# A change to a kernel

A Trainium2 kernel in raw Bass. Each change is traced through the code before it is run; then its result is given, and at the end why.

## The inputs

From the reference program:

~~~python
D_MODEL = 1024
BATCH = 1
SEQ = 1024
DEPTH = 1
CHUNK = 64
HEAD_DIM = 64
ATT_HEADS = (D_MODEL // 2) // HEAD_DIM
ATT_KV_HEADS = ATT_HEADS // 4
ATT_GROUP = ATT_HEADS // ATT_KV_HEADS
WINDOW = 128
WINDOW_CHUNKS = WINDOW // CHUNK
RWKV_HEADS = (D_MODEL // 2) // HEAD_DIM
ATT_WIDTH = ATT_HEADS * HEAD_DIM
KV_WIDTH = ATT_KV_HEADS * HEAD_DIM
RWKV_WIDTH = RWKV_HEADS * HEAD_DIM
MIX_WIDTH = ATT_WIDTH + RWKV_WIDTH
DECAY_LORA = 64
AAA_LORA = 64
GATE_LORA = 128
ATT_PROJ = ATT_WIDTH + 2 * KV_WIDTH
RWKV_PROJ = 3 * RWKV_WIDTH + DECAY_LORA + AAA_LORA + GATE_LORA
IN_PROJ = ATT_PROJ + RWKV_PROJ
ATT_SPLITS = [ATT_WIDTH, ATT_WIDTH + KV_WIDTH]
RWKV_SPLITS = [RWKV_WIDTH, 2 * RWKV_WIDTH, 3 * RWKV_WIDTH,
               3 * RWKV_WIDTH + DECAY_LORA, 3 * RWKV_WIDTH + DECAY_LORA + AAA_LORA]
D_FF = 2816
CONV_WIDTH = 3
NORM_EPS = 1e-6
GN_EPS = HEAD_DIM * 1e-5
kernel_name = "hymba_swa_sink_rwkv7_convglu_sandwich"
_drawn_inputs = setup_inputs
def setup_inputs(seed: int = 0) -> dict:
    key = jax.random.key(seed)
    ks = jax.random.split(key, 24)
    L = DEPTH
    nrm = lambda k, shape, scale: jax.random.normal(k, shape, jnp.float32) * scale
    gain = lambda k, n: 1.0 + nrm(k, (L, n), 0.02)
    return {
        "x": nrm(ks[0], (BATCH, SEQ, D_MODEL), 1.0),
        "norm_mix_pre": gain(ks[1], D_MODEL),
        "w_in": nrm(ks[2], (L, D_MODEL, IN_PROJ), D_MODEL ** -0.5),
        "attn_sinks": nrm(ks[3], (L, ATT_HEADS), 0.5),
        "rwkv_mu": jax.random.uniform(ks[4], (L, RWKV_PROJ), jnp.float32, 0.0, 1.0),
        "rwkv_w0": jax.random.uniform(ks[5], (L, RWKV_WIDTH), jnp.float32, -5.0, 1.0),
        "rwkv_w_w2": nrm(ks[6], (L, DECAY_LORA, RWKV_WIDTH), DECAY_LORA ** -0.5),
        "rwkv_a0": nrm(ks[7], (L, RWKV_WIDTH), 0.1),
        "rwkv_w_a2": nrm(ks[8], (L, AAA_LORA, RWKV_WIDTH), AAA_LORA ** -0.5),
        "rwkv_w_g2": nrm(ks[9], (L, GATE_LORA, RWKV_WIDTH), GATE_LORA ** -0.5),
        "rwkv_k_k": 0.85 + nrm(ks[10], (L, RWKV_WIDTH), 0.05),
        "rwkv_k_a": 1.0 + nrm(ks[11], (L, RWKV_WIDTH), 0.05),
        "rwkv_r_k": nrm(ks[12], (L, RWKV_HEADS, HEAD_DIM), 0.1),
        "rwkv_ln_w": gain(ks[13], RWKV_WIDTH),
        "rwkv_ln_b": nrm(ks[14], (L, RWKV_WIDTH), 0.01),
        "w_out": nrm(ks[15], (L, MIX_WIDTH, D_MODEL), MIX_WIDTH ** -0.5),
        "norm_mix_post": gain(ks[16], D_MODEL),
        "norm_ffn_pre": gain(ks[17], D_MODEL),
        "ffn_w_up": nrm(ks[18], (L, D_MODEL, 2 * D_FF), D_MODEL ** -0.5),
        "ffn_conv_w": nrm(ks[19], (L, CONV_WIDTH, 2 * D_FF), CONV_WIDTH ** -0.5),
        "ffn_conv_b": nrm(ks[20], (L, 2 * D_FF), 0.01),
        "ffn_w_down": nrm(ks[21], (L, D_FF, D_MODEL), D_FF ** -0.5),
        "norm_ffn_post": gain(ks[22], D_MODEL),
    }
def setup_inputs(seed=0):
    import zlib
    import numpy as np
    out = dict(_drawn_inputs(seed))
    spreads = {}
    factors = {'attn_sinks': 3.284,
     'rwkv_ln_w': 3.805,
     'rwkv_ln_b': 7.996,
     'norm_mix_post': 3.477,
     'norm_ffn_pre': 3.439,
     'ffn_conv_b': 6.858,
     'norm_ffn_post': 4.904}
    for name, (base, spread) in spreads.items():
        noise = np.random.default_rng([zlib.crc32(name.encode()), seed]).standard_normal(out[name].shape)
        drawn = base * np.exp(spread * noise) if base else spread * noise
        out[name] = __import__('jax').numpy.asarray(drawn.astype(out[name].dtype))
    for name, factor in factors.items():
        out[name] = (out[name] * factor).astype(out[name].dtype)
    return out
~~~

## The kernel

This version passes the check below. Parts that the changes do not touch are left out, as marked.

~~~python
from contextlib import ExitStack
import numpy as np
import concourse.bass as bass
from concourse import mybir
P = 128
D, SEQ, HALF, FF = 1024, 1024, 512, 2816
HALVES, NT = SEQ // HALF, HALF // P
KT = D // P
CH, HD, HEADS, NP = 64, 64, 8, 4
PJ = FF // P
WIN = 3 * CH
LEVELS = (1, 2, 4, 8, 16, 32)
RAWS, SPLITS = 4, 2
DECAY = float(np.exp(-0.5))
EPS, GN_EPS = 1e-6, HD * 1e-5
# ... lines 16 to 26 left out
    def after(self, name, it=0):
        return self.base + self.names.index(name) + 1 + it * len(self.names)
    def end(self):
        return self.base + len(self.names) * self.times
    def step(self, name):
        assert self.names[self.at % len(self.names)] == name, (self.names[self.at % len(self.names)], name)
        self.at += 1
        return 1
def norm_steps():
    pe = [f"tr{i}_{b}" for i in range(NT) for b in range(2)]
    act = [f"sq{i}" for i in range(NT)] + ["root"] + [f"hi{i}_{b}" for i in range(NT) for b in range(2)]
    vec = ["ms", "rstd", "xs0"] + [n for i in range(NT) for n in ([f"xs{i + 1}"] if i < 3 else []) + [f"lo{i}_0", f"lo{i}_1"]]
# ... lines 39 to 41 left out
def loop_steps(more, gated):
    g0, g1, g2 = gate_steps(gated)
    lv = [[f"Y{v}_0", f"Y{v}_1"] for v in range(7)]
    tt = [[f"TT{v}_0", f"TT{v}_1"] for v in range(7)]
    tr = [[f"T{v}_0", f"T{v}_1"] for v in range(7)]
    pe = (["G0", "G1", "trA", "trV"] + lv[1] + ["sc0", "sc1", "trK", "MKA0"] + tr[1]
          + lv[2] + ["sc2"] + tt[2] + ["sc3", "MKA1"] + tr[2]
          + lv[3] + ["MRB0"] + tt[3] + ["trB"] + (["gp"] if gated else []) + tr[3]
          + lv[4] + ["MRB1"] + tt[4] + ["PT0"] + tr[4]
          + lv[5] + ["MRK0"] + tt[5] + ["PT1", "MRK1"] + tr[5]
          + lv[6] + ["X1"] + tt[6] + ["PT2", "PT3", "Z", "TAT", "bonus",
# ... lines 53 to 58 left out
    vec = (["RT", "wend", "G0", "G1", "Y1_0", "TT1_0", "Y1_1", "TT1_1", "sb0", "sb1", "MKA0", "mx0", "mx1"]
           + lv[2] + ["sb2"] + tt[2] + ["mx2", "sb3", "mx3", "m", "nm", "sd", "MKA1"] + g0
           + lv[3] + ["MRB0"] + tt[3] + g1 + lv[4] + ["MRB1"] + tt[4] + lv[5] + ["MRK0"] + tt[5] + g2 + ["MRK1", "den", "rden"]
           + lv[6] + tt[6] + (["Lp"] if more else []) + ["bon", "Ha", "PV"]
# ... lines 63 to 65 left out
def plan(sems):
    npe, nact, nvec = norm_steps()
    units = [f"u{u}" for u in range(20)]
# ... lines 69 to 71 left out
    phases = {
        "norm": (npe, nact + first, nvec, [], 1),
        "rkv": (units[:4], both, shift, units[:4], 3),
        "lora": (units[:4], ["s0", "e0", "sq0", "s1", "e1", "sq1", "s2", "e2", "th", "sq2", "s3", "sq3", "e3", "sg"],
                 shift[:8] + [f"kr{p}" for p in range(NP)], units[:4], 1),
        "q": (["ss", "w0", "a0", "vt"] + [f"{k}{p}" for p in range(1, NP) for k in "wa"] + [f"bc{p}" for p in range(NP)]
              + units[:4],
              ["root", "w_0", "a_0", "vt"] + [f"{k}{p}" for p in range(1, NP) for k in ("w_", "a_")]
# ... lines 80 to 82 left out
              units[:4] + ["zp"], 1),
# ... lines 84 to 93 left out
        "out": (units[:8], [f"s{u}" for u in range(5)] + [f"qa{i}" for i in range(NT)] + ["s5", "s6", "s7"],
                [], units[:8], 1),
        "post": (npe, [f"qb{i}" for i in range(NT)] + ["proot", "sq0", "root0", "sq1", "root1", "hi0_0", "hi0_1",
                       "sq2", "root2", "sq3", "root3"] + [f"hi{i}_{b}" for i in range(1, NT) for b in range(2)],
                 ["ss", "pms", "prstd", "ma0", "mb0", "h0", "ma1", "mb1", "ma2", "mb2", "h2", "ms0", "rstd0", "xs0",
                  "ma3", "mb3", "h3", "ms1", "rstd1", "xs1", "lo0_0", "lo0_1", "ms2", "rstd2", "xs2",
                  "ms3", "rstd3", "xs3", "lo1_0", "lo1_1", "lo2_0", "lo2_1", "lo3_0", "lo3_1"],
                 ["h1"], 1),
        "up": (units[:4], ["s0", "eg0", "s1", "ev0", "ge0", "s2", "eg1", "s3", "ev1", "ge1"],
               [f"{k}{n}" for n in range(2) for k in
# ... lines 104 to 112 stand in the diff
    early = {"norm": ([], [], [], [], 1),
             "down0": (units[:5] + [n for i in range(NT) for n in [f"tr{i}_0", f"tr{i}_1", f"u{5 + i}"]] + units[9:11],
# ... lines 115 to 128 stand in the diff
                s = Steps(sems[eng], names, base[eng], row[4])
                base[eng] = s.end()
                half[name][eng] = s
        halves.append(half)
    return halves, list(phases)
def build(nc, a, out):
    with ExitStack() as ctx:
        def sem(name):
            return ctx.enter_context(nc.semaphore(name))
        lo_end = (nc.sbuf_base + 31) // 32 * 32
        cursor = [lo_end]
        def sb(name, shape, dt=F32, at=None):
            size = int(np.prod(shape[1:])) * 4
            where = cursor[0] if at is None else at
            t = nc.alloc_sbuf_tensor_at("s_" + name, list(shape), dt, offset=where)
# ... lines 144 to 146 left out
        bank = [ctx.enter_context(nc.psum_tensor(f"bank{b}", [P, 512], F32)) for b in range(8)]
# ... lines 148 to 157 left out
        kT = sb("kT", [P, P + HALF])
        vA = sb("vA", [P, NT + 1, P])
        gain = sb("gain", [P, D])
        small = sb("small", [P, 64])
# ... lines 162 to 164 left out
        raw = [sb(f"raw{n}", [P, D]) for n in range(RAWS)]
        whi = [sb(f"whi{n}", [P, D], F32R) for n in range(SPLITS)]
        wlo = [sb(f"wlo{n}", [P, D], F32R) for n in range(SPLITS)]
        xhi_at = cursor[0]
        xhi = sb("xhi", [P, KT, HALF], F32R)
        xlo = sb("xlo", [P, KT, HALF], F32R)
# ... lines 171 to 178 left out
        sg = sb("sg", [P, HALF])
# ... lines 180 to 186 left out
        wa = sb("wa", [P, HALF])
        gd = sb("gd", [P, HALF])
        vT = sb("vT", [P, HALF])
        th = sb("th", [HD, HALF])
        shr = [sb(f"shr{n}", [P, 1 + HALF]) for n in range(2)]
        shd = sb("shd", [P, HALF])
        rn = sb("rn", [8, 3, HALF])
        sq = [sb(f"sq{p}", [P, HALF]) for p in range(NP)]
# ... lines 195 to 218 left out
        ghi = sb("ghi", [P, PJ, HALF], F32R)
        glo = sb("glo", [P, PJ, HALF], F32R)
        hres = sb("hres", [P, NT, D])
        fo_at = cursor[0]
        cr = [[sb(f"cr{n}{m}", [P, 2 + HALF]) for m in range(2)] for n in range(2)]
        cc = [[sb(f"cc{n}{m}", [P, HALF]) for m in range(2)] for n in range(2)]
        gl = sb("gl", [P, HALF])
        endF = cursor[0]
        xt_at = free
        xn = nc.alloc_sbuf_tensor_at("s_xn", [P, NT, D], F32, offset=xt_at)
# ... lines 229 to 235 stand in the diff
        const_in, mix_in = sem("const_in"), sem("mix_in")
        w_in_ = [sem(f"w_raw{n}") for n in range(RAWS)]
        x_in = [sem(f"x_in{i}") for i in range(NT)]
        gain_in, h_in, y_out = sem("gain_in"), sem("h_in"), sem("y_out")
        halves, order = plan(sems)
        pe_steps, act_steps, vec_steps, pool_steps = (sems[n] for n in ("pe", "act", "vec", "pool"))
        def after(hf, phase, eng, name, it=0):
            return halves[hf][phase][eng].after(name, it)
        def tile_pass(ph, t):
            return t - 1 if ph == "mix" else 0
        def tile_counts(hf, ph, t):
            def done(eng, name):
                return after(hf, ph, eng, name, tile_pass(ph, t))
            def last(eng, name):
# ... lines 250 to 252 left out
            return done, last
# ... lines 254 to 257 left out
            def after(self, name):
                return self.steps.after(name, self.it)
        def begin(e, hf, phase, me):
# ... lines 261 to 265 left out
            e.wait_ge(pool_steps, steps["pool"].base)
# ... lines 267 to 270 left out
        UNITS = {"rkv": (4, 3), "lora": (4, 1), "q": (4, 1), "out": (8, 1), "up": (4, PJ // 2), "down0": (11, 1), "down1": (11, 1)}
# ... lines 272 to 277 left out
        for hf in range(HALVES):
# ... lines 279 to 282 left out
        def landed(hf, ph, u, it=0):
# ... lines 284 to 297 left out
        def hi_done(hf, ph, u, it):
# ... lines 299 to 302 left out
            where, name, last = {"rkv": ("norm", u, 0), "lora": ("rkv", u + 2, 2), "q": ("lora", u + 2, 0),
                                 "out": ("gate", u, 0), "up": ("out", u + 6, 0),
                                 "down0": ("up", u + 2, PJ // 2 - 1), "down1": ("down0", u + 9, 0)}[ph]
            if ph == "rkv" and hf:
                return after(hf - 1, "down1", "act", f"s{u + 9}")
            return after(hf, where, "act", f"s{name}", last)
        def split_hi(e, hf, ph, u, it, st, name):
# ... lines 310 to 313 left out
            e.activation(whi[u % SPLITS][:], raw[u % RAWS][:], ACT.Copy).then_inc(act_steps, st.step(name))
        def split_lo(e, hf, ph, u, it):
            e.wait_ge(act_steps, hi_done(hf, ph, u, it))
            e.tensor_tensor(wlo[u % SPLITS][:], raw[u % RAWS][:], whi[u % SPLITS][:].bitcast(F32),
                            ALU.subtract).then_inc(pool_steps, halves[hf][ph]["pool"].step(f"u{u}"))
        block = ctx.enter_context(nc.Block())
        @block.sync
        def _(e):
            def load(hf, ph, u, it, src, dst=None):
                used = slot_before(hf, ph, u, it, RAWS)
                if used:
                    e.wait_ge(pool_steps, after(used[0], used[1], "pool", f"u{used[2]}", used[3]))
# ... lines 326 to 331 left out
            def x_tiles(hf):
                for i in range(NT):
                    e.dma_start(xr[:, i, :], xrow[:, hf * NT + i, :]).then_inc(x_in[i], 16)
                e.dma_start(gain[:], a["g_mix_pre"]).then_inc(gain_in, 16)
# ... lines 336 to 342 left out
            for hf in range(HALVES):
# ... lines 344 to 349 left out
                before = halves[hf - 1]["last"] if hf else halves[hf]["norm"]
# ... lines 351 to 363 left out
                e.dma_start(gain[:], a["g_mix_post"]).then_inc(gain_in, 16)
                for u in range(8):
                    if u == 6:
# ... lines 367 to 369 left out
                        e.wait_ge(pool_steps, halves[hf]["gate"]["pool"].end())
                        for i in range(NT):
                            e.dma_start(hres[:, i, :], xrow[:, hf * NT + i, :]).then_inc(h_in, 16)
# ... lines 373 to 382 left out
                for n in range(2):
                    for u in range(11):
                        if u == 5 and n == 0 and hf + 1 < HALVES:
                            e.wait_ge(vec_steps, halves[hf]["up"]["vec"].end())
                            e.wait_ge(act_steps, halves[hf]["up"]["act"].end())
                            x_tiles(hf + 1)
                        if u == 5 and n == 1:
                            e.wait_ge(vec_steps, halves[hf]["down0"]["vec"].end())
                            e.dma_start(gain[:], a["g_ffn_post"]).then_inc(gain_in, 16)
                        load(hf, f"down{n}", u, 0, wd[:, 2 * u:2 * u + 2, 512 * n:512 * n + 512], r2[u % RAWS])
                if hf + 1 < HALVES:
# ... lines 394 to 400 stand in the diff
        def _(e):
            e.wait_ge(const_in, 32)
            def turn(hf, ph, name, dst, pieces):
                for n, src in enumerate(pieces):
                    m = e.transpose(dst[:, P * n:P * n + P], src, ident)
                m.then_inc(pe_steps, halves[hf][ph]["pe"].step(name))
            def norm_tile(hf, ph, i, src):
                e.wait_ge(vec_steps, after(hf, ph, "vec", f"xs{i}"))
                for b in range(2):
# ... lines 410 to 412 left out
            def columns(hf, ph, u, it, dst):
                e.wait_ge(pool_steps, after(hf, ph, "pool", f"u{u}", it))
# ... lines 415 to 421 left out
            def rows(hf, ph, u, it, lhs_hi, lhs_lo, k0, banks, first_k, last_k):
                e.wait_ge(pool_steps, after(hf, ph, "pool", f"u{u}", it))
# ... lines 424 to 433 left out
            def lora_tiles(hf):
# ... lines 435 to 437 left out
                for p in range(NP):
                    m = e.matmul(bank[6][0:8, :], ones8[:, p, :], sq[p][:], start=p == 0, stop=p == NP - 1)
                m.then_inc(pe_steps, st.step("ss"))
# ... lines 441 to 456 left out
            def mix_tile(hf, ph, t):
                st = halves[hf][ph]["pe"]
                done, last = tile_counts(hf, ph, t)
# ... lines 460 to 510 left out
                e.wait_ge(vec_steps, last("vec", "Hb"))
                products("G0", 0, bank[2], AN, BT)
                e.wait_ge(act_steps, last("act", "Ub1"))
                products("G1", 1, bank[3], AN, BT)
                turn(hf, ph, "trA", bank[0], [AN[:, P * p:P * p + P] for p in range(NP)])
                e.wait_ge(act_steps, last("act", "Y"))
# ... lines 517 to 522 left out
                e.wait_ge(pool_steps, last("pool", "BP"))
# ... lines 524 to 590 left out
                e.wait_ge(pool_steps, done("pool", "RK"))
# ... lines 592 to 641 left out
            for hf in range(HALVES):
# ... lines 643 to 647 left out
                else:
                    e.wait_ge(vec_steps, after(hf - 1, "down0", "vec", "lo3_1"))
# ... lines 650 to 670 left out
                for n, name in enumerate(TURNS):
# ... lines 672 to 674 left out
                    if name == "y3":
                        e.wait_ge(pool_steps, after(hf, "gate", "pool", "gg"))
# ... lines 677 to 689 left out
                for n in range(2):
                    if n:
                        e.wait_ge(act_steps, after(hf, "down0", "act", "f1"))
                        e.wait_ge(vec_steps, after(hf, "down0", "vec", "f3"))
                    for u in range(11):
                        if u == 10 and n == 0:
                            e.wait_ge(vec_steps, after(hf, "up", "vec", "lo1", PJ // 2 - 1))
                        if n == 0 and hf + 1 < HALVES and 5 <= u < 9:
                            norm_tile(hf, "down0", u - 5, xr)
                        rows(hf, f"down{n}", u, 0, ghi, glo, 2 * u, bank[4:8], 0, PJ - 1)
        @block.scalar
        def _(e):
            def square(hf, ph, i, src, junk=jk):
                if i:
                    e.wait_ge(act_steps, after(hf, ph, "act", f"sq{i - 1}"))
                e.activation(junk[:], src[:, i, :], ACT.Square, accum_out=small[:, i:i + 1]).then_inc(act_steps, halves[hf][ph]["act"].step(f"sq{i}"))
            def root(hf, ph):
                e.wait_ge(vec_steps, after(hf, ph, "vec", "ms"))
                e.activation(small[:, 8:12], small[:, 4:8], ACT.Sqrt).then_inc(act_steps, halves[hf][ph]["act"].step("root"))
            def columns_hi(hf, ph, i):
                for b in range(2):
                    e.wait_ge(pe_steps, after(hf, ph, "pe", f"tr{i}_{b}"))
                    e.activation(xhi[:, 4 * b:4 * b + 4, P * i:P * i + P],
                                 bank[2 * (i % 2) + b][:].rearrange("p (k n) -> p k n", k=4), ACT.Copy).then_inc(act_steps, halves[hf][ph]["act"].step(f"hi{i}_{b}"))
            def ready(hf, ph, t, between=None):
# ... lines 715 to 719 left out
                if ph != "prep":
                    e.wait_ge(vec_steps, after(hf, ph, "vec", "wend", it))
                    e.wait_ge(pool_steps, tile_counts(hf, ph, t - 1)[1]("pool", "BP"))
# ... lines 723 to 729 left out
                e.activation(qs[:], tile(qT).rearrange("p (j n) -> p j n", j=NP), ACT.Copy, scale=HD ** -0.5).then_inc(act_steps, st.step("qs"))
                e.activation(kw[:], kT[:, bass.ds(t * P + CH, WIN)], ACT.Copy).then_inc(act_steps, st.step("kw"))
            def mix_tile(hf, ph, t):
                st = halves[hf][ph]["act"]
                done, last = tile_counts(hf, ph, t)
                def act(name, dst, src, fn=ACT.Copy, **kw):
# ... lines 736 to 748 left out
                def ex(h):
                    act(f"ex{h}", pr[:, h, CH:2 * P], scb[:, h, :], ACT.Exp, bias=den8[:, 1, h:h + 1],
                        accum_out=den8[:, 3, h:h + 1])
# ... lines 752 to 754 left out
                e.wait_ge(pool_steps, last("pool", "BV"))
# ... lines 756 to 766 left out
                if ph != "mix_first":
                    e.wait_ge(vec_steps, done("vec", "gyc"))
                    act("gsq", gsq[:], gyn[:], ACT.Square)
# ... lines 770 to 796 left out
            for hf in range(HALVES):
                if hf == 0:
                    begin(e, hf, "norm", "act")
                    for i in range(NT):
                        e.wait_ge(x_in[i], 16)
                        square(hf, "norm", i, xr)
                    root(hf, "norm")
# ... lines 804 to 809 left out
                def project(g, last):
                    for n in range(4):
                        if n < 2:
                            split_hi(e, hf, "rkv", n + 2, g, st, f"s{n}")
                        elif last:
# ... lines 815 to 820 left out
                        e.activation(shr[n % 2][:, 1:1 + HALF], bank[n][:], ACT.Copy).then_inc(act_steps, st.step(f"e{n}"))
# ... lines 822 to 825 left out
                dst = [shr[0][:, 1:1 + HALF], shr[1][:, 1:1 + HALF], kT[:, P:P + HALF], vT[:]]
                def squares(p):
                    k_p = rkv[:, 1, :, P * p:P * p + P]
                    e.activation(sq[p][:].rearrange("p (t n) -> p t n", t=NT), k_p, ACT.Square,
                                 scale=par[:, KK_ + p:KK_ + p + 1]).then_inc(act_steps, st.step(f"sq{p}"))
                for n in range(4):
# ... lines 832 to 839 left out
                    e.activation(dst[n], bank[n][:], ACT.Copy).then_inc(act_steps, st.step(f"e{n}"))
# ... lines 841 to 848 left out
                e.wait_ge(pe_steps, after(hf, "q", "pe", "ss"))
                e.activation(rn[:, 0, :], bank[6][0:8, :], ACT.Sqrt).then_inc(act_steps, st.step("root"))
                for p in range(NP):
# ... lines 852 to 856 left out
                    if p == 0:
                        e.wait_ge(pe_steps, after(hf, "q", "pe", "vt"))
                        e.activation(vA[:, 1:1 + NT, :], bank[7][:].rearrange("p (t n) -> p t n", t=NT), ACT.Copy).then_inc(act_steps, st.step("vt"))
                def queries(n, st):
                    e.wait_ge(pe_steps, after(hf, "q", "pe", f"u{n}"))
                    e.activation(qT[:, :, P * n:P * n + P], bank[n][:].rearrange("p (t n) -> p t n", t=NT), ACT.Copy).then_inc(act_steps, st.step(f"e{n}"))
# ... lines 863 to 877 left out
                def hi(name):
# ... lines 879 to 881 left out
                    e.activation(xhi[:, 4 * b:4 * b + 4, P * i:P * i + P],
                                 bank[i][:].rearrange("p (k n) -> p k n", k=4), ACT.Copy).then_inc(act_steps, st.step(f"hi_{name}"))
                e.wait_ge(pe_steps, after(hf, "gate", "pe", "gp"))
                e.activation(gb[:], bank[7][:], ACT.Copy).then_inc(act_steps, st.step("gb"))
                hi("a0")
                e.wait_ge(vec_steps, after(hf, "gate", "vec", "gyc"))
                e.activation(gsq[:], gyn[:], ACT.Square).then_inc(act_steps, st.step("gsq"))
# ... lines 889 to 896 left out
                for u in range(8):
                    if u == 5:
                        e.wait_ge(pe_steps, after(hf, "out", "pe", "u3"))
                        for i in range(NT):
                            if i:
                                e.wait_ge(act_steps, after(hf, "out", "act", f"qa{i - 1}"))
                            e.activation(pj[:, 0:512], bank[i][:], ACT.Square, accum_out=small[:, 16 + i:17 + i]).then_inc(act_steps, st.step(f"qa{i}"))
# ... lines 904 to 909 left out
                for i in range(NT):
                    if i:
                        e.wait_ge(act_steps, after(hf, "post", "act", f"qb{i - 1}"))
                    e.activation(pj[:, 0:512], bank[4 + i][:], ACT.Square, accum_out=small[:, 20 + i:21 + i]).then_inc(act_steps, st.step(f"qb{i}"))
                e.wait_ge(vec_steps, after(hf, "post", "vec", "pms"))
                e.activation(small[:, 28:32], small[:, 24:28], ACT.Sqrt).then_inc(act_steps, st.step("proot"))
                for i in range(NT):
                    if i == 1:
                        e.wait_ge(pool_steps, after(hf, "post", "pool", "h1"))
                    else:
                        e.wait_ge(vec_steps, after(hf, "post", "vec", f"h{i}"))
                    e.wait_ge(act_steps, after(hf, "post", "act", f"sq{i - 1}" if i else "qb3"))
                    e.activation(pj[:], hres[:, i, :], ACT.Square, accum_out=small[:, i:i + 1]).then_inc(act_steps, st.step(f"sq{i}"))
                    e.wait_ge(vec_steps, after(hf, "post", "vec", f"ms{i}"))
                    e.activation(small[:, 8 + i:9 + i], small[:, 4 + i:5 + i], ACT.Sqrt).then_inc(act_steps, st.step(f"root{i}"))
# ... lines 925 to 930 left out
                def hidden(g, last):
                    for u in range(4):
# ... lines 933 to 935 left out
                        elif last:
                            split_hi(e, hf, "down0", u - 2, 0, st, f"s{u}")
# ... lines 938 to 941 left out
                        e.activation(cr[n][m][:, 2:2 + HALF], bank[u][:], ACT.Copy).then_inc(act_steps, st.step(f"e{k}{n}"))
# ... lines 943 to 947 left out
                    hidden(g, False)
                hidden(PJ // 2 - 1, True)
                for n in range(2):
                    ph = f"down{n}"
                    st = halves[hf][ph]["act"]
                    for u in range(11):
                        if u < 9:
                            split_hi(e, hf, ph, u + 2, 0, st, f"s{u}")
                        elif n == 0:
# ... lines 957 to 962 stand in the diff
                                    e.wait_ge(x_in[i], 16 * (hf + 2))
                                e.wait_ge(pe_steps, halves[hf]["up"]["pe"].end())
                                square(hf, ph, 2 * u - 4, xr)
                                square(hf, ph, 2 * u - 3, xr)
                            elif u == NT:
# ... lines 968 to 979 stand in the diff
            for n, cell in enumerate((shcar[:], cvcar[:], vA[:, 0, :], H[0][:])):
                e.memset(cell, 0.0).then_inc(sems["vec"], 1)
            def rstd(v, hf, ph):
                e.wait_ge(act_steps, after(hf, ph, "act", "sq3"))
                e.tensor_scalar(small[:, 4:8], small[:, 0:4], 1.0 / D, EPS, ALU.mult, ALU.add).then_inc(vec_steps, v.step("ms"))
                e.wait_ge(act_steps, after(hf, ph, "act", "root"))
                e.reciprocal(small[:, 12:16], small[:, 8:12]).then_inc(vec_steps, v.step("rstd"))
                e.wait_ge(vec_steps, v.after("rstd"))
            def columns_lo(v, hf, ph, i):
# ... lines 989 to 992 left out
            def norm(v, hf, ph, src, dst, gains):
                rstd(v, hf, ph)
                e.wait_ge(gain_in, 16 * gains)
                def scaled(i):
                    e.scalar_tensor_tensor(dst[:, i, :], src[:, i, :], small[:, 12 + i:13 + i], gain[:], ALU.mult, ALU.mult).then_inc(vec_steps, v.step(f"xs{i}"))
# ... lines 998 to 1002 left out
            def shift_tile(v, n, copied, mu, car, dst, four=True):
# ... lines 1004 to 1007 left out
                e.tensor_tensor(shd[:], s[:, 0:HALF], s[:, 1:1 + HALF], ALU.subtract).then_inc(vec_steps, v.step(f"d{n}"))
                e.wait_ge(vec_steps, v.after(f"d{n}"))
                x, y = shd[:], s[:, 1:1 + HALF]
                if four:
                    x, y = (z.rearrange("p (t n) -> p t n", t=NT) for z in (x, y))
                e.scalar_tensor_tensor(dst, x, mu, y, ALU.mult, ALU.add).then_inc(vec_steps, v.step(f"s{n}"))
                e.tensor_copy(car, s[:, HALF:HALF + 1]).then_inc(vec_steps, v.step(f"c{n}"))
            def ready(hf, ph, t, part=2):
# ... lines 1016 to 1021 left out
                if part != 0:
                    e.wait_ge(act_steps, after(hf, ph, "act", "Ep", v.it))
                    e.scalar_tensor_tensor(AN[:], tile(kk), -1.0, shifted[:], ALU.mult, ALU.mult).then_inc(vec_steps, v.step("AN"))
                    e.tensor_tensor(BT[:], tile(av), Ei[:], ALU.mult).then_inc(vec_steps, v.step("BT"))
                    e.tensor_tensor(KTl[:], tile(rkv[:, 1]), Ei[:], ALU.mult).then_inc(vec_steps, v.step("KT"))
                    e.tensor_copy(Vst[:], tile(rkv[:, 2])).then_inc(vec_steps, v.step("Vst"))
            def centre(v, t):
                rows = rows_y[:, bass.ds(t, 1), :].rearrange("p a (h n) -> p (a h) n", h=HEADS)
                e.tensor_reduce(den8[:, 8, :], rows, AX, ALU.add).then_inc(vec_steps, v.step("gsum"))
                e.wait_ge(vec_steps, v.after("gsum"))
                e.tensor_scalar(den8[:, 8, :], den8[:, 8, :], 1.0 / HD, None, ALU.mult).then_inc(vec_steps, v.step("gmean"))
# ... lines 1033 to 1035 left out
            def variance(v, squared):
                e.wait_ge(act_steps, squared)
                e.tensor_reduce(den8[:, 6, :], gsq[:].rearrange("p (h n) -> p h n", h=HEADS), AX, ALU.add).then_inc(vec_steps, v.step("gssq"))
                e.wait_ge(vec_steps, v.after("gssq"))
                e.tensor_scalar(den8[:, 6, :], den8[:, 6, :], 1.0 / HD, GN_EPS, ALU.mult, ALU.add).then_inc(vec_steps, v.step("gvar"))
            def scale(v, root):
                e.wait_ge(act_steps, root)
                e.reciprocal(den8[:, 8, :], den8[:, 7, :]).then_inc(vec_steps, v.step("grstd"))
                e.wait_ge(vec_steps, v.after("grstd"))
                g8 = gyn[:].rearrange("p (h n) -> p h n", h=HEADS)
                e.tensor_tensor(g8, g8, den8[:, 8, :].unsqueeze(2).to_broadcast([P, HEADS, HD]), ALU.mult).then_inc(vec_steps, v.step("gyn"))
            def mix_tile(hf, ph, t):
                v = Pass(hf, ph, tile_pass(ph, t))
                done, last = tile_counts(hf, ph, t)
# ... lines 1050 to 1055 left out
                def masked(name, dst, odd, b, mask, src=None):
                    e.wait_ge(pe_steps, done("pe", name))
                    e.tensor_tensor(dst[:, odd], four(b[:]), over(mask), ALU.mult).then_inc(vec_steps, v.step(name))
                def scores(j):
                    h2 = slice(4 * (j % 2) + 2 * (j // 2), 4 * (j % 2) + 2 * (j // 2) + 2)
                    e.wait_ge(pe_steps, done("pe", f"sc{j}"))
                    e.tensor_tensor(scb[:, h2, :], bank[6 + j % 2][:, 0:2 * WIN].rearrange("p (a n) -> p a n", a=2), table[:, h2, :], ALU.add).then_inc(vec_steps, v.step(f"sb{j}"))
# ... lines 1063 to 1069 left out
                def TT(lv):
                    for odd in range(2):
                        e.wait_ge(pe_steps, done("pe", f"TT{lv}_{odd}"))
                        e.tensor_tensor(Tt[:, odd], four(bank[4 + odd][:]), Tt[:, odd], ALU.add).then_inc(vec_steps, v.step(f"TT{lv}_{odd}"))
                e.wait_ge(pe_steps, last("pe", "YU"))
                e.tensor_tensor(RT[:], tile(rkv[:, 0]), E[:], ALU.mult).then_inc(vec_steps, v.step("RT"))
                e.wait_ge(pool_steps, last("pool", "Wb"))
# ... lines 1077 to 1079 left out
                e.wait_ge(pool_steps, last("pool", "BV"))
                for odd in range(2):
                    masked(f"Y1_{odd}", Yb, odd, bank[4 + odd], level[0])
                    e.wait_ge(vec_steps, v.after(f"Y1_{odd}"))
                    e.tensor_tensor(Tt[:, odd], Yb[:, odd], over(ident), ALU.add).then_inc(vec_steps, v.step(f"TT1_{odd}"))
# ... lines 1085 to 1098 left out
                e.tensor_scalar(den8[:, 1, :], den8[:, 5, :], -1.0, None, ALU.mult).then_inc(vec_steps, v.step("nm"))
                e.tensor_tensor(den8[:, 2, :], sink, den8[:, 5, :], ALU.subtract).then_inc(vec_steps, v.step("sd"))
                masked("MKA1", MKA, 1, bank[0], upper)
                if ph != "mix_first":
                    e.wait_ge(act_steps, last("act", "Y"))
                    e.wait_ge(pool_steps, last("pool", "BV"))
# ... lines 1105 to 1120 left out
                e.tensor_tensor(den8[:, 4, :], den8[:, 3, :], den8[:, 4, :], ALU.add).then_inc(vec_steps, v.step("den"))
                e.wait_ge(vec_steps, v.after("den"))
                e.reciprocal(den8[:, 0, :], den8[:, 4, :]).then_inc(vec_steps, v.step("rden"))
# ... lines 1124 to 1128 left out
                e.tensor_copy(small[:, 32:40], bank[7][:, 0:8]).then_inc(vec_steps, v.step("bon"))
                for c in range(2):
                    nm = "ab"[c]
                    e.wait_ge(pe_steps, done("pe", "HB" + nm))
                    e.wait_ge(pool_steps, done("pool", "W" + nm))
                    b = bank[5] if c == 0 else bank[2]
                    e.tensor_tensor(H[1 - c][:], HW[:], b[:, 0:NP * HD].rearrange("p (a n) -> p a n", a=NP), ALU.add).then_inc(vec_steps, v.step("H" + nm))
                    if c == 0:
                        e.wait_ge(pe_steps, done("pe", "PV"))
                        e.wait_ge(vec_steps, v.after("rden"))
                        e.tensor_tensor(rows_a[:, bass.ds(t, 1), :].rearrange("p a (h n) -> p (a h) n", h=HEADS), bank[6][:].rearrange("p (h n) -> p h n", h=HEADS),
                                        den8[:, 0, :].unsqueeze(2).to_broadcast([P, HEADS, CH]), ALU.mult).then_inc(vec_steps, v.step("PV"))
                    if c == 0 and ph != "mix_end":
                        e.wait_ge(pool_steps, last("pool", "BP"))
                        ready(hf, ph, t + 1, 1)
            for hf in range(HALVES):
# ... lines 1145 to 1162 left out
                for p in range(NP):
                    e.tensor_scalar(kk[:, :, P * p:P * p + P], rkv[:, 1, :, P * p:P * p + P], par[:, KK_ + p:KK_ + p + 1], None, ALU.mult).then_inc(vec_steps, v.step(f"kr{p}"))
                v = Pass(hf, "q")
                e.wait_ge(act_steps, after(hf, "q", "act", "root"))
                e.tensor_scalar(rn[:, 1, :], rn[:, 0, :], 1e-12, None, ALU.max).then_inc(vec_steps, v.step("nmax"))
                e.wait_ge(vec_steps, v.after("nmax"))
                e.reciprocal(rn[:, 2, :], rn[:, 1, :]).then_inc(vec_steps, v.step("rn"))
                for p in range(NP):
# ... lines 1171 to 1176 left out
                    e.tensor_scalar(tmp, av[part], 1.0, par[:, KA + p:KA + p + 1], ALU.subtract, ALU.mult).then_inc(vec_steps, v.step(f"t{p}"))
                    e.wait_ge(vec_steps, v.after(f"t{p}"))
                    e.scalar_tensor_tensor(k_p, tmp, 1.0, k_p, ALU.add, ALU.mult).then_inc(vec_steps, v.step(f"k{p}"))
                def scan(v, t):
                    e.tensor_tensor_scan(L[:, t, :], chunks[:], sig[:, t, :], 0.0, ALU.mult, ALU.add).then_inc(vec_steps, v.step(f"scan{t}"))
                e.wait_ge(act_steps, after(hf, "q", "act", "w_3"))
                scan(v, 0)
                for p in range(NP):
                    part = (slice(None), slice(None), slice(P * p, P * p + P))
                    e.wait_ge(pe_steps, after(hf, "q", "pe", f"bc{p}"))
                    e.tensor_tensor(kk[part], kk[part], norms[p][:].rearrange("p (t n) -> p t n", t=NT), ALU.mult).then_inc(vec_steps, v.step(f"kn{p}"))
                    e.wait_ge(vec_steps, v.after(f"kn{p}"))
                    e.tensor_tensor(av[part], av[part], kk[part], ALU.mult).then_inc(vec_steps, v.step(f"b{p}"))
                e.wait_ge(vec_steps, v.after("scan0"))
                ready(hf, "prep", 0, 0)
                e.wait_ge(pool_steps, after(hf, "q", "pool", "u2"))
# ... lines 1193 to 1217 left out
                e.wait_ge(act_steps, after(hf, "post", "act", "qb3"))
                e.tensor_tensor(small[:, 24:28], small[:, 16:20], small[:, 20:24], ALU.add).then_inc(vec_steps, v.step("ss"))
                e.wait_ge(vec_steps, v.after("ss"))
                e.tensor_scalar(small[:, 24:28], small[:, 24:28], 1.0 / D, EPS, ALU.mult, ALU.add).then_inc(vec_steps, v.step("pms"))
                e.wait_ge(act_steps, after(hf, "post", "act", "proot"))
                e.reciprocal(small[:, 40:44], small[:, 28:32]).then_inc(vec_steps, v.step("prstd"))
# ... lines 1224 to 1226 left out
                def mixture(i):
                    e.scalar_tensor_tensor(xn[:, i, 0:512], bank[i][:], small[:, 40 + i:41 + i], gain[:, 0:512], ALU.mult, ALU.mult).then_inc(vec_steps, v.step(f"ma{i}"))
                    e.scalar_tensor_tensor(xn[:, i, 512:1024], bank[4 + i][:], small[:, 40 + i:41 + i], gain[:, 512:1024], ALU.mult, ALU.mult).then_inc(vec_steps, v.step(f"mb{i}"))
                def residual(i):
                    e.wait_ge(vec_steps, v.after(f"mb{i}"))
                    e.tensor_tensor(hres[:, i, :], hres[:, i, :], xn[:, i, :], ALU.add).then_inc(vec_steps, v.step(f"h{i}"))
                def normalised(i):
                    e.wait_ge(act_steps, after(hf, "post", "act", f"sq{i}"))
                    e.tensor_scalar(small[:, 4 + i:5 + i], small[:, i:i + 1], 1.0 / D, EPS, ALU.mult, ALU.add).then_inc(vec_steps, v.step(f"ms{i}"))
                    e.wait_ge(act_steps, after(hf, "post", "act", f"root{i}"))
                    e.reciprocal(small[:, 12 + i:13 + i], small[:, 8 + i:9 + i]).then_inc(vec_steps, v.step(f"rstd{i}"))
                    e.wait_ge(vec_steps, v.after(f"rstd{i}"))
                    e.scalar_tensor_tensor(xn[:, i, :], hres[:, i, :], small[:, 12 + i:13 + i], gain2[:], ALU.mult, ALU.mult).then_inc(vec_steps, v.step(f"xs{i}"))
# ... lines 1240 to 1255 left out
                with e.Fori(0, PJ // 2) as g:
                    v = Pass(hf, "up", g)
                    for n in range(2):
# ... lines 1259 to 1263 left out
                        for m, k in gv:
                            e.wait_ge(act_steps, after(hf, "up", "act", f"e{k}{n}", g))
                            e.tensor_scalar(cc[n][m][:], cr[n][m][:, 2:2 + HALF], col(CW + 4 * PJ, m), col(CB, m), ALU.mult, ALU.add).then_inc(vec_steps, v.step(f"c{k}{n}"))
                            for tap in (1, 0):
                                e.wait_ge(vec_steps, v.after(f"{'c' if tap else '1'}{k}{n}"))
                                e.scalar_tensor_tensor(cc[n][m][:], cr[n][m][:, tap:tap + HALF], col(CW + 2 * PJ * tap, m), cc[n][m][:], ALU.mult, ALU.add).then_inc(vec_steps, v.step(f"{tap}{k}{n}"))
                            e.tensor_copy(cvcar[:, bass.ds(g * 2 + (PJ * m + n), 1), :].rearrange("p a n -> p (a n)"), cr[n][m][:, HALF:HALF + 2]).then_inc(vec_steps, v.step(f"k{k}{n}"))
                        e.wait_ge(act_steps, after(hf, "up", "act", f"ge{n}", g))
                        e.wait_ge(vec_steps, v.after(f"0v{n}"))
                        e.tensor_tensor(cc[n][0][:], gl[:], cc[n][1][:], ALU.mult).then_inc(vec_steps, v.step(f"m{n}"))
                        e.wait_ge(vec_steps, v.after(f"m{n}"))
                        part = ghi[:, bass.ds(g * 2 + n, 1), :].rearrange("p a d -> p (a d)")
                        e.tensor_copy(part, cc[n][0][:]).then_inc(vec_steps, v.step(f"hi{n}"))
                        e.wait_ge(vec_steps, v.after(f"hi{n}"))
                        e.tensor_tensor(glo[:, bass.ds(g * 2 + n, 1), :].rearrange("p a d -> p (a d)"), cc[n][0][:], part.bitcast(F32), ALU.subtract).then_inc(vec_steps, v.step(f"lo{n}"))
                for n in range(2):
                    ph = f"down{n}"
# ... lines 1281 to 1296 stand in the diff
            for cell in (kT[:, 0:P], HW[:], rn[:, 0, :]):
                e.memset(cell, 0.0).then_inc(sems["pool"], 1)
            e.wait_ge(const_in, 32)
            def tt(hf, ph, name, dst, x, y, op):
                e.tensor_tensor(dst, x, y, op).then_inc(pool_steps, halves[hf][ph]["pool"].step(name))
            def ready(hf, ph, t):
                it = tile_pass(ph, t - 1)
                c8 = lambda x: x[:].rearrange("p (c n) -> p c n", c=8)
                wc = c8(E)[:, :, CH - 1:CH].to_broadcast([P, 8, CH])
                e.wait_ge(vec_steps, after(hf, ph, "vec", "KT", it))
                tt(hf, ph, "KP", c8(KP), c8(KTl), wc, ALU.mult)
                tt(hf, ph, "BP", c8(BP), c8(BT), wc, ALU.mult)
            def gate(hf, ph, t, scaled, gated):
# ... lines 1310 to 1313 left out
                tt(hf, ph, "glw", gyn[:], gyn[:], lnw[:], ALU.mult)
                e.wait_ge(pool_steps, steps.after("glw", it))
                tt(hf, ph, "glb", gyn[:], gyn[:], lnb[:], ALU.add)
                e.wait_ge(pool_steps, steps.after("glb", it))
                tt(hf, ph, "gbv", gyn[:], gyn[:], row(bv), ALU.add)
                e.wait_ge(pool_steps, steps.after("gbv", it))
                e.wait_ge(act_steps, gated)
                tt(hf, ph, "gg", row(rows_y), gyn[:], gb[:], ALU.mult)
            def mix_tile(hf, ph, t):
                done, last = tile_counts(hf, ph, t)
                c8 = lambda x: x[:].rearrange("p (c n) -> p c n", c=8)
                tile = lambda x, n: x[:, n, bass.ds(t, 1), :].rearrange("p a d -> p (a d)")
                e.wait_ge(pe_steps, last("pe", "bonus"))
                tt(hf, ph, "RK", RKp[:], tile(rkv, 0), tile(rkv, 1), ALU.mult)
                e.wait_ge(vec_steps, done("vec", "sb3"))
                e.nop(nofuse=True)
                e.tensor_copy(table[:, :, 0:CH], edge[:]).then_inc(pool_steps, halves[hf][ph]["pool"].step("tab"))
                def decayed(c):
                    w = wend[:].rearrange("p (a c) -> p a c", a=NP)[:, :, c:c + 1].to_broadcast([P, NP, HD])
                    tt(hf, ph, "W" + "ab"[c], HW[:], H[c][:], w, ALU.mult)
# ... lines 1334 to 1338 left out
                tt(hf, ph, "BV", bv[:, bass.ds(t, 1), :].rearrange("p a (h n) -> p (a h) n", h=HEADS), c8(Vt),
                   small[:, 32:40].unsqueeze(2).to_broadcast([P, HEADS, HD]), ALU.mult)
# ... lines 1341 to 1344 left out
            for hf in range(HALVES):
# ... lines 1346 to 1355 left out
                e.memset(pr[:, :, 0:CH], 0.0).then_inc(pool_steps, st.step("zp"))
# ... lines 1357 to 1365 left out
                e.tensor_copy(kT[:, 0:P], kT[:, HALF:HALF + P]).then_inc(pool_steps, st.step("kT"))
                e.tensor_copy(vA[:, 0, :], vA[:, NT, :]).then_inc(pool_steps, st.step("vA"))
                gate(hf, "gate", NT - 1, after(hf, "gate", "vec", "gyn"), after(hf, "gate", "act", "gb"))
                for u in range(8):
                    split_lo(e, hf, "out", u, 0)
                e.wait_ge(vec_steps, after(hf, "post", "vec", "mb1"))
                tt(hf, "post", "h1", hres[:, 1, :], hres[:, 1, :], xn[:, 1, :], ALU.add)
                for u in range(4):
                    split_lo(e, hf, "up", u, 0)
                with e.Fori(1, PJ // 2) as g:
                    for u in range(4):
                        split_lo(e, hf, "up", u, g)
# ... lines 1378 to 1383 stand in the diff
    same = (i[:, None] // CH) == (i[None, :] // CH)
    eye = np.eye(P, dtype=f)
    lower = (same & (i[:, None] > i[None, :])).astype(f)
    r, c = np.arange(CH)[:, None], np.arange(CH)[None, :]
    levels = []
    for b in LEVELS:
        m = (r // (2 * b) == c // (2 * b)) & (r // b % 2 == 0) & (c // b % 2 == 1)
        levels.append(np.kron(np.eye(2, dtype=f), m.astype(f)))
    ones8 = np.zeros((P, NP, 8), f)
# ... lines 1393 to 1407 left out
def kernel(**inputs):
# ... lines 1409 to 1441 left out
    out = nc.dram_tensor("out", (SEQ, D), F32, kind="ExternalOutput").ap()
    build(nc, aps, out)
    r = run_bass_kernel_spmd(nc, [arrays], core_ids=[0])
    return r.results[0]["out"].reshape(1, SEQ, D)
~~~

## The check

Each version is built for the chip and then run in the instruction-level simulator with its race detector on. The run must end, and the outputs must be finite and agree with the reference within bounds. A version can fail by a data race, a semaphore race, a deadlock, NaN or inf, wrong values, a read of memory that it has not written, or a refusal by the build. The simulator fills memory that was never written with NaN and refuses most reads of bytes that still belong to an earlier tile.

## Change 1, to the kernel above

~~~diff
--- before.py
+++ after.py
@@ -104,9 +104,11 @@
                 ("ig", "iv", "cg", "1g", "0g", "kg", "cv", "1v", "0v", "kv", "m", "hi", "lo")],
                units[:4], PJ // 2),
         "down0": (units[:11], [f"s{u}" for u in range(11)] + ["f0", "f1"], ["f2", "f3"], units[:11], 1),
-        "down1": (units[:11], [f"s{u}" for u in range(9)] + ["f0", "f1"], ["f2", "f3"], units[:11], 1),
-        "last": ([], [f"sq{i}" for i in range(NT)] + ["root"],
-                 ["ms", "rstd"] + [f"{k}{i}" for i in range(NT) for k in ("m", "y")], [], 1),
+        "down1": (units[:11], [f"s{u}" for u in range(4)] + [f"qa{i}" for i in range(NT)]
+                  + [f"s{u}" for u in range(4, 9)], [], units[:11], 1),
+        "last": ([], [f"qb{i}" for i in range(NT)] + ["root"],
+                 ["ss", "ms", "rstd"] + [f"{k}{i}" for i in range(NT) for k in ("ma", "mb", "y") if k + str(i) != "y1"],
+                 ["y1"], 1),
     }
     base = dict(pe=0, act=0, vec=4, pool=3)
     s11 = phases["down0"][1]
@@ -115,14 +117,16 @@
                        s11[:3] + ["sq0", "sq1", s11[3], "sq2", "sq3", s11[4], "root"]
                        + [n for i in range(NT) for n in (s11[5 + i], f"hi{i}_0", f"hi{i}_1")] + s11[9:],
                        nvec + ["f2", "f3"], units[:11], 1),
-             "down1": (units[:11], s11, ["f2", "f3"], units[:11], 1)}
+             "down1": (units[:11], s11[:4] + [f"qa{i}" for i in range(NT)] + s11[4:], [], units[:11], 1),
+             "last": (*phases["last"][:2],
+                      ["ss", "ms", "rstd"] + [f"{k}{i}" for i in range(NT) for k in ("ma", "mb", "y")], [], 1)}
     halves = []
     for hf in range(HALVES):
         half = {}
         for name, row in phases.items():
             if name == "norm" and hf:
                 row = early["norm"]
-            elif name in ("down0", "down1") and hf + 1 < HALVES:
+            elif name in ("down0", "down1", "last") and hf + 1 < HALVES:
                 row = early[name]
             half[name] = {}
             for eng, names in zip(("pe", "act", "vec", "pool"), row):
@@ -229,7 +233,7 @@
         jk = nc.alloc_sbuf_tensor_at("s_jk", [P, D], F32, offset=xhi_at + KT * HALF * 4)
         gain2 = nc.alloc_sbuf_tensor_at("s_gain2", [P, D], F32, offset=xt_at + 4096 * NT)
         pj = nc.alloc_sbuf_tensor_at("s_pj", [P, D], F32, offset=fo_at)
-        fj = nc.alloc_sbuf_tensor_at("s_fj", [P, D], F32, offset=xt_at)
+        fj = nc.alloc_sbuf_tensor_at("s_fj", [P, HALF], F32, offset=fo_at + 4096 * NT)
         xr, fo = (nc.alloc_sbuf_tensor_at(f"s_{n}", [P, NT, D], F32, offset=fo_at) for n in ("xr", "fo"))
         assert max(endB, endD, endF, cursor[0]) <= nc.sbuf_usable_end
         sems = {e: sem(f"{e}_steps") for e in ("pe", "act", "vec", "pool")}
@@ -394,7 +398,10 @@
                     first_units(hf + 1)
                     e.wait_ge(pe_steps, halves[hf]["down1"]["pe"].end())
                 for i in range(NT):
-                    e.wait_ge(vec_steps, after(hf, "last", "vec", f"y{i}"))
+                    if i == 1 and hf + 1 == HALVES:
+                        e.wait_ge(pool_steps, after(hf, "last", "pool", "y1"))
+                    else:
+                        e.wait_ge(vec_steps, after(hf, "last", "vec", f"y{i}"))
                     e.dma_start(yrow[:, hf * NT + i, :], hres[:, i, :]).then_inc(y_out, 16)
             e.wait_ge(y_out, 16 * NT * HALVES)
         @block.tensor
@@ -957,6 +964,11 @@
                             split_hi(e, hf, "down1", u - 9, 0, st, f"s{u}")
                         elif hf + 1 < HALVES:
                             split_hi(e, hf + 1, "rkv", u - 9, 0, st, f"s{u}")
+                        if n == 1 and u == 3:
+                            e.wait_ge(vec_steps, after(hf, "down0", "vec", "f3"))
+                            for i in range(NT):
+                                e.wait_ge(act_steps, after(hf, ph, "act", f"qa{i - 1}") if i else after(hf, "down0", "act", "f1"))
+                                e.activation(fj[:], fo[:, i, 0:512], ACT.Square, accum_out=small[:, 16 + i:17 + i]).then_inc(act_steps, st.step(f"qa{i}"))
                         if n == 0 and hf + 1 < HALVES:
                             if u in (2, 3):
                                 for i in range(NT):
@@ -968,12 +980,16 @@
                                 root(hf, ph)
                             elif 0 <= u - NT - 1 < NT:
                                 columns_hi(hf, ph, u - NT - 1)
-                    e.wait_ge(pe_steps, after(hf, ph, "pe", "u10"))
-                    for i in range(2):
-                        e.activation(fo[:, i, 512 * n:512 * n + 512], bank[4 + i][:], ACT.Copy).then_inc(act_steps, st.step(f"f{i}"))
+                    if n == 0:
+                        e.wait_ge(pe_steps, after(hf, ph, "pe", "u10"))
+                        for i in range(2):
+                            e.activation(fo[:, i, 0:512], bank[4 + i][:], ACT.Copy).then_inc(act_steps, st.step(f"f{i}"))
                 begin(e, hf, "last", "act")
+                st = halves[hf]["last"]["act"]
                 for i in range(NT):
-                    square(hf, "last", i, fo, fj)
+                    if i:
+                        e.wait_ge(act_steps, after(hf, "last", "act", f"qb{i - 1}"))
+                    e.activation(fj[:], bank[4 + i][:], ACT.Square, accum_out=small[:, 20 + i:21 + i]).then_inc(act_steps, st.step(f"qb{i}"))
                 root(hf, "last")
         @block.vector
         def _(e):
@@ -1281,16 +1297,26 @@
                     v = Pass(hf, ph)
                     if n == 0 and hf + 1 < HALVES:
                         norm(v, hf, ph, xr, xr, 3)
-                    e.wait_ge(pe_steps, after(hf, ph, "pe", "u10"))
-                    for i in (2, 3):
-                        e.tensor_copy(fo[:, i, 512 * n:512 * n + 512], bank[4 + i][:]).then_inc(vec_steps, v.step(f"f{i}"))
+                    if n == 0:
+                        e.wait_ge(pe_steps, after(hf, ph, "pe", "u10"))
+                        for i in (2, 3):
+                            e.tensor_copy(fo[:, i, 0:512], bank[4 + i][:]).then_inc(vec_steps, v.step(f"f{i}"))
                 begin(e, hf, "last", "vec")
                 v = Pass(hf, "last")
-                rstd(v, hf, "last")
+                e.wait_ge(act_steps, after(hf, "last", "act", "qb3"))
+                e.tensor_tensor(small[:, 0:4], small[:, 16:20], small[:, 20:24], ALU.add).then_inc(vec_steps, v.step("ss"))
+                e.wait_ge(vec_steps, v.after("ss"))
+                e.tensor_scalar(small[:, 4:8], small[:, 0:4], 1.0 / D, EPS, ALU.mult, ALU.add).then_inc(vec_steps, v.step("ms"))
+                e.wait_ge(act_steps, after(hf, "last", "act", "root"))
+                e.reciprocal(small[:, 12:16], small[:, 8:12]).then_inc(vec_steps, v.step("rstd"))
+                e.wait_ge(vec_steps, v.after("rstd"))
                 e.wait_ge(gain_in, 16 * (4 + 2 * hf))
                 for i in range(NT):
-                    e.scalar_tensor_tensor(fo[:, i, :], fo[:, i, :], small[:, 12 + i:13 + i], gain[:], ALU.mult, ALU.mult).then_inc(vec_steps, v.step(f"m{i}"))
-                    e.wait_ge(vec_steps, v.after(f"m{i}"))
+                    e.scalar_tensor_tensor(fo[:, i, 0:512], fo[:, i, 0:512], small[:, 12 + i:13 + i], gain[:, 0:512], ALU.mult, ALU.mult).then_inc(vec_steps, v.step(f"ma{i}"))
+                    e.scalar_tensor_tensor(fo[:, i, 512:1024], bank[4 + i][:], small[:, 12 + i:13 + i], gain[:, 512:1024], ALU.mult, ALU.mult).then_inc(vec_steps, v.step(f"mb{i}"))
+                    if i == 1 and hf + 1 == HALVES:
+                        continue
+                    e.wait_ge(vec_steps, v.after(f"mb{i}"))
                     e.tensor_tensor(hres[:, i, :], hres[:, i, :], fo[:, i, :], ALU.add).then_inc(vec_steps, v.step(f"y{i}"))
         @block.gpsimd
         def _(e):
@@ -1378,6 +1404,9 @@
                 for n in range(2):
                     for u in range(11):
                         split_lo(e, hf, f"down{n}", u, 0)
+                if hf + 1 == HALVES:
+                    e.wait_ge(vec_steps, after(hf, "last", "vec", "mb1"))
+                    tt(hf, "last", "y1", hres[:, 1, :], hres[:, 1, :], fo[:, 1, :], ALU.add)
 def constants():
     f = np.float32
     i = np.arange(P)
~~~

### Trace

1. Hunks in order.
   - Plan rows: `down1` act loses `f0`,`f1` and gains `qa0..3`, and its vec row becomes empty. `last` gets `qb`, `root`, `ss`, `ma`/`mb`, and a Pool `y1`.
   - `early`: `down1` act row becomes `s11[:4] + qa + s11[4:]` with an empty vec row. A `last` row without Pool steps is added, and the selection covers `last`.
   - `fj` becomes [P, HALF] at `fo_at + 4096 * NT`.
   - sync: the store of tile 1 in the final half waits on Pool.
   - ScalarE: `qa` squares of `fo[:, i, 0:512]` are added after `s3` of `down1`.
   - ScalarE: `f0`,`f1` are kept for n == 0 only; `last` squares banks 4 to 7 into `fj` and `small[:, 20:24]`.
   - VectorE: `f2`,`f3` are kept for n == 0 only; `last` gets `ss`, and `ma`/`mb` read `fo` and the banks.
   - Pool: `y1` is added in the final half.

2. Counts for the final half (hf = 1), `down1`, act.
   - The row is `s0..s3`, `qa0..qa3`, `s4..s8`: 4 + 4 + 5 = 13.
   - In the code, u = 0..3 emit `s0..s3`, and u == 3 then emits `qa0..qa3`. u = 4..8 emit `s4..s8`.
   - u = 9 and 10 emit nothing, because `elif hf + 1 < HALVES` is false. The trailing `f` block runs only for `n == 0`.
   - That gives 13 emitted against 13 planned, in the same order.

3. Counts for the first half (hf = 0), `down0`, act.
   - `s11 = phases["down0"][1]` is `[s0..s10] + ["f0", "f1"]`, a list of 13 names.
   - The early `down0` row ends in `s11[9:]`, which is `s9, s10, f0, f1`.
   - The code at n = 0 emits `f0`,`f1` after the loop, so this row still agrees.
   - The passing `down1` row was plain `s11` with `f0`,`f1` inside it. The passing code emitted them for both n, so 13 matched 13 there.

4. Counts for the first half, `down1`, act. Does the new row still match?
   - `s11[:4]` gives `s0..s3`, then four `qa`. `s11[4:]` gives `s4..s10` plus `f0`,`f1`, nine names. The total is 4 + 4 + 9 = 17.
   - The code emits `s0..s3`, `qa0..qa3` and `s4..s8`. u = 9, 10 emit `s9`,`s10` through `split_hi(e, hf + 1, "rkv", u - 9, ...)`. The total is 15.
   - `f0` and `f1` sit under `if n == 0:` and are never emitted at n = 1. The plan counts two increments that no instruction makes.

5. Does anything absorb the difference?
   - `step` asserts only `self.names[self.at % len(self.names)] == name`. The first 15 names match in order, so this assertion does not fire.
   - `end()` returns `self.base + len(self.names) * self.times`, and the plan sets `base[eng] = s.end()`.
   - With B as the act base of hf 0 `down1`, the act base of `last` is B + 17.
   - `act_steps` really stands at B + 15 once every `down1` ScalarE instruction is complete.
   - Whether an unprinted line checks that each Steps object was used up cannot be seen.

6. Run `last` on ScalarE for hf = 0.
   - `begin(e, hf, "last", "act")` is mostly left out; its printed wait is on the Pool base.
   - At i = 0, `qb0` has no own wait. If issued, it raises `act_steps` to B + 16.
   - At i = 1, `e.wait_ge(act_steps, after(hf, "last", "act", "qb0"))` asks for B + 17 + 0 + 1 = B + 18.
   - Only ScalarE raises `act_steps`, and its stream is in order. The value stays at B + 16 and `qb1` never starts.

7. VectorE at the same point: it waits for `after(hf, "last", "act", "qb3")` = B + 21. The counter is at B + 16, so it cannot proceed to `ss`. sync waits for vec `y0`, and the next half's ScalarE work lies behind the stuck wait. No other engine can release the cycle.

8. Counts for the other engines.
   - The early `down1` vec row is `[]` and VectorE emits nothing there at n = 1.
   - The early `last` vec row is `ss, ms, rstd`, then `ma, mb, y` per tile: 3 + 12 = 15. The code emits 15, since its `continue` needs `hf + 1 == HALVES`.
   - The final half skips vec `y1`, giving 14. Its row filter `k + str(i) != "y1"` also gives 14.
   - Pool `y1` is planned and emitted only in the final half. These agree.

9. Memory for `fj`.
   - It covers bytes 16384 to 18432 past `fo_at`, while `fo` ends at 16384.
   - The four `cr` tiles take at least 4 × 2056 = 8224 bytes and the four `cc` tiles 8192, so `gl` starts at or after 16416. The region end is at least 18464, past 18432.
   - The overlap with `cc[1][1]` and `gl` concerns data of `up`. The wait on `down0` vec `f3` comes after all VectorE reads of `up`.

10. Banks 4 to 7.
   - PE overwrites them in `down1` only after `down0` `f1` and `f3`.
   - In the final half VectorE reads them after `qb3`, so ScalarE and VectorE do not share a bank at once. The Trainium skill's page "PSUM — Partial Sum Buffer" makes same-bank concurrent access by two engines a collision, reads included; the `qb3` wait keeps the two streams apart.
   - PE for the next half starts in banks 0 to 3 as far as printed. The waits before `ss` in bank 6 are partly left out.

11. Operands: `ma` has only SBUF tensor inputs, and `mb` has one PSUM tensor, `bank[4 + i]`. Pool `y1` reads `hres` and `fo`, both SBUF, after vec `mb1`. All are legal for their engines.

12. Weighing: memory, banks and operands show no certain fault. The stale `f0`,`f1` in the early `down1` row inflate every later act threshold by two. The first self-wait after it, B + 18 against an attainable B + 16, should stop ScalarE in the first half on every schedule. The expected first failure is a deadlock.

Verdict before the run: it deadlocks (chance of passing: 3 in 100).

### Result

The version deadlocked.

~~~text
DeadlockException: Deadlock detected!
simulate(): machine quiescent with 7 timeline(s) still parked — deadlock:
  Core 0: ACT waits for an instruction of its own.
  The program has branches, so an instruction said to be still to come may never run.
  Core 0: ACT is stuck at I-7056 (EventSemaphore, just before kernel.py:992): act_steps (Sem101) is 438 and must be >= 440. ACT I-7057 (Activation, kernel.py:992) would add 1, but comes 1 instruction after this wait, on the same engine; 275 more instructions would add to it.
  Core 0: PL is stuck at I-10506 (TensorTensor, kernel.py:321): act_steps (Sem101) is 438 and must be >= 446. ACT I-7057 (Activation, kernel.py:992) would add 1, but comes 1 instruction after I-7056, where ACT is stuck; 275 more instructions would add to it.
  Core 0: SP is stuck at I-382 (DMACopy, kernel.py:405): vec_steps (Sem102) is 696 and must be >= 702. DVE I-9048 (TensorTensor, kernel.py:1307) would add 1, but comes 2 instructions after I-9046, where DVE is stuck; 337 more instructions would add to it.
  Core 0: DVE is stuck at I-9046 (EventSemaphore, just before kernel.py:1307): act_steps (Sem101) is 438 and must be >= 440. ACT I-7057 (Activation, kernel.py:992) would add 1, but comes 1 instruction after I-7056, where ACT is stuck; 275 more instructions would add to it.
  Core 0: PE is stuck at I-10851 (FusedRegOps, just before kernel.py:425): act_steps (Sem101) is 438 and must be >= 439. ACT I-7057 (Activation, kernel.py:992) would add 1, but comes 1 instruction after I-7056, where ACT is stuck; 275 more instructions would add to it.
~~~

## Trying a fix

Steps 4 and 5 found it. From DVE's line, base B + 17 = 440 gives B = 423; ACT's 438 = B + 15 equals what `down1` emits. Pool's 446 = 440 + 5 + 1 agrees. The repair must drop `f0`,`f1` from the early row's tail, `s11[4:]`; `down0` still emits them.

~~~diff
--- before.py
+++ after.py
@@ -118,5 +118,5 @@
                        + [n for i in range(NT) for n in (s11[5 + i], f"hi{i}_0", f"hi{i}_1")] + s11[9:],
                        nvec + ["f2", "f3"], units[:11], 1),
-             "down1": (units[:11], s11[:4] + [f"qa{i}" for i in range(NT)] + s11[4:], [], units[:11], 1),
+             "down1": (units[:11], s11[:4] + [f"qa{i}" for i in range(NT)] + s11[4:11], [], units[:11], 1),
              "last": (*phases["last"][:2],
                       ["ss", "ms", "rstd"] + [f"{k}{i}" for i in range(NT) for k in ("ma", "mb", "y")], [], 1)}
~~~

The row becomes `s0` to `s3`, four `qa`, `s4` to `s10`: 15 names for 15 increments, so the base of `last` is 438, which is reached. Later ScalarE bases fall by two with it. The final half already agrees. What remains is what the deadlock hid: banks 4 to 7 are now read until the end of `last`, and `fj` lies over old `up` data. The waits seem to cover both, though some are not printed. Chance of passing: 88 in 100.

The patched version passed the check.

The pass confirms that dropping two names from the early `down1` row cures the fault. It adds no wait, gives up nothing of the change, and no other printed place needs mending; the patched version was not run on a chip. In the try, "From DVE's line, base B + 17 = 440" rests on an act wait in the left-out part of `begin`, and "440 + 5 + 1" on the left-out start of the `rkv` row; both readings are likely, not shown.

## Why change 1 failed

The rule comes from the code: an engine that waits on its own counter must not ask for more than the increments issued before that wait. Before the change, the `f0`, `f1` copies ran for both n, so plain `s11` was a true count for the early `down1`. A chip would hang too (not run): the Trainium skill's page "Debugging Trainium Hangs" lists unsatisfiable semaphore waits as a cause.

The trace in hindsight. Steps 4 and 5 decided it, and they hold.

Step 6 is false in "The value stays at B + 16". If B is 423, as the likely act wait in `begin` gives, the counter is at B + 15 and the parked wait asks for B + 17, so `qb0` itself never starts. The step noted that `begin` is mostly left out, but did not allow for an act wait there.

Step 7 is false in "The counter is at B + 16": it is B + 15. VectorE stops at 440, not at `qb3`, which would be B + 21 = 444.

Step 12 repeats "B + 18 against an attainable B + 16"; the pair is B + 17 against B + 15.

The doubt in step 5 is settled: no check on unused names stopped the build. The left-out waits before `ss` in step 10 stay unprinted, though the patched version ran with no race reported.

To carry over. When a change makes a copy conditional on the pass number and semaphore thresholds come from name lists, count every variant of the list against the increments emitted, slices of another phase's row included. A check that compares names only as they are emitted misses surplus names at the end of a list.
